# A change to a kernel

A Trainium2 kernel in Tile. Each change is traced through the code before it is run; then its result is given, and at the end why.

## The inputs

From the reference program:

~~~python
D_MODEL = 1024
BATCH = 1
SEQ = 256
DEPTH = 2
PLE_DIM = 256
N_EVEN = (DEPTH + 1) // 2
N_ODD = DEPTH // 2
DA_HEADS = 4
DA_HEAD_DIM = 64
DA_V_DIM = 2 * DA_HEAD_DIM
DA_QK_WIDTH = DA_HEADS * 2 * DA_HEAD_DIM
DA_WIDTH = DA_HEADS * DA_V_DIM
ROPE_THETA = 500000.0
ROT_DIM = DA_HEAD_DIM // 4
Q_BLOCK = 128
SC_WIDTH = 512
SC_WIDTH_CONV = 3
EVEN_IN_WIDTH = 3 * DA_QK_WIDTH // 2 * 2 // 2 * 0 + DA_QK_WIDTH * 2 + DA_WIDTH + 3 * SC_WIDTH
GM_WIDTH = D_MODEL
GM_GROUPS = 8
GM_GROUP_CH = GM_WIDTH // GM_GROUPS
GM_CHUNK = 128
D_FF = 2816
N_EXPERTS = 8
TOP_K = 2
MOE_BLOCK = 256
RMS_EPS = 1e-6
LN_EPS = 1e-5
kernel_name = "hybrid_diffattn_shortconv_gmlp_moe_ple"
_drawn_inputs = setup_inputs
def setup_inputs(seed: int = 0) -> dict:
    key = jax.random.key(seed)
    ks = list(jax.random.split(key, 40))
    cnt = [0]
    def nk():
        cnt[0] += 1
        return ks[cnt[0] - 1]
    def nrm(shape, scale):
        return scale * jax.random.normal(nk(), shape, jnp.float32)
    def gain(shape):
        return 1.0 + nrm(shape, 0.05)
    x = nrm((BATCH, SEQ, D_MODEL), 1.0)
    p = nrm((DEPTH, BATCH, SEQ, PLE_DIM), 1.0)
    positions = (jax.random.randint(nk(), (BATCH, 1), 0, 1024, jnp.int32)
                 + jnp.arange(SEQ, dtype=jnp.int32)[None, :])
    dsc = D_MODEL ** -0.5
    return {
        "x": x,
        "p": p,
        "positions": positions,
        "ln_mix": gain((DEPTH, D_MODEL)),
        "ln_ffn": gain((DEPTH, D_MODEL)),
        "ln_ple": gain((DEPTH, D_MODEL)),
        "a_w_in": nrm((N_EVEN, D_MODEL, EVEN_IN_WIDTH), dsc),
        "a_lambda": nrm((N_EVEN, 4, DA_HEAD_DIM), 0.1),
        "a_subln": gain((N_EVEN, DA_V_DIM)),
        "a_conv_w": nrm((N_EVEN, SC_WIDTH, SC_WIDTH_CONV), SC_WIDTH_CONV ** -0.5),
        "a_w_out": nrm((N_EVEN, DA_WIDTH + SC_WIDTH, D_MODEL), (DA_WIDTH + SC_WIDTH) ** -0.5),
        "ffn_w1": nrm((N_EVEN, D_MODEL, D_FF), dsc),
        "ffn_w3": nrm((N_EVEN, D_MODEL, D_FF), dsc),
        "ffn_w2": nrm((N_EVEN, D_FF, D_MODEL), D_FF ** -0.5),
        "c_w_in": nrm((N_ODD, D_MODEL, 2 * GM_WIDTH), dsc),
        "c_ln_g": gain((N_ODD, GM_WIDTH)),
        "c_ln_b": nrm((N_ODD, GM_WIDTH), 0.02),
        "c_w_s": nrm((N_ODD, GM_GROUPS, GM_CHUNK, GM_CHUNK), GM_CHUNK ** -0.5),
        "c_b_s": 1.0 + nrm((N_ODD, GM_GROUPS, GM_CHUNK), 0.1),
        "c_w_out": nrm((N_ODD, GM_WIDTH, D_MODEL), GM_WIDTH ** -0.5),
        "router_w": nrm((N_ODD, D_MODEL, N_EXPERTS), dsc),
        "moe_w1": nrm((N_ODD, N_EXPERTS, D_MODEL, D_FF), dsc),
        "moe_w3": nrm((N_ODD, N_EXPERTS, D_MODEL, D_FF), dsc),
        "moe_w2": nrm((N_ODD, N_EXPERTS, D_FF, D_MODEL), D_FF ** -0.5),
        "ple_gate": nrm((DEPTH, D_MODEL, D_MODEL), dsc),
        "ple_proj": nrm((DEPTH, PLE_DIM, D_MODEL), PLE_DIM ** -0.5),
        "final_norm": gain((D_MODEL,)),
    }
def setup_inputs(seed=0):
    import zlib
    import numpy as np
    out = dict(_drawn_inputs(seed))
    spreads = {}
    factors = {'ln_ple': 3.459, 'c_ln_b': 4.948, 'c_ln_g': 3.056}
    for name, (base, spread) in spreads.items():
        noise = np.random.default_rng([zlib.crc32(name.encode()), seed]).standard_normal(out[name].shape)
        drawn = base * np.exp(spread * noise) if base else spread * noise
        out[name] = jnp.asarray(drawn.astype(out[name].dtype))
    for name, factor in factors.items():
        out[name] = (out[name] * factor).astype(out[name].dtype)
    return out
~~~

## The kernel

This version passes the check below. Parts that the changes do not touch are left out, as marked.

~~~python
import math
from contextlib import ExitStack
import numpy as np
import concourse.bass as bass
import concourse.tile as tile
from concourse import mybir
# ... lines 7 to 12 stand in the diff
ALU = mybir.AluOpType
AX = mybir.AxisListType
PSUM = bass.MemoryType.PSUM
P = 128
D = 1024
F = 2816
NE = 8
CAP = 128
SLICES = [384] * 6 + [256] * 2
SOFF = [sum(SLICES[:i]) for i in range(len(SLICES))]
# ... lines 23 to 40 stand in the diff
        off = 0
        for n in lens:
            self.chunks.append((i, off, n))
            off += n
    def rows(self, units):
        total = sum(u[3] for u in units)
        room = total % RAWC or RAWC
        i = 0
        while i < len(units):
            j, n = i, 0
            while j < len(units) and n < room:
                n += units[j][3]
                j += 1
            assert n == room
            parts, off, a = [], 0, i
            while a < j:
                b = a + 1
                while b < j and units[b][0] is units[a][0] and units[b][2:] == units[a][2:] \
                        and units[b][1] == units[b - 1][1] + 1:
                    b += 1
                w, k, c0, n1 = units[a]
                src = w[k * P:(k + b - a) * P, c0:c0 + n1].rearrange("(k p) f -> p k f", p=P)
                parts.append((off, n1, b - a, src))
                off += n1 * (b - a)
                a = b
            r = room % CVC or CVC
            self.add(parts, [r] + [CVC] * ((room - r) // CVC))
            i, room = j, RAWC
    def slab(self, w, s):
# ... lines 70 to 91 stand in the diff
        self.n_conv += 1
        if self.n_conv == len(self.chunks) or self.chunks[self.n_conv][0] != ti:
            self.loaded.pop(0)
# ... lines 95 to 101 stand in the diff
        hi, lo, m = self.cur
        o = self.pos
        self.pos += n
        assert self.pos <= m
        return hi[:, o:o + n], lo[:, o:o + n]
@with_exitstack
def decoder_trunk(ctx: ExitStack, tc: tile.TileContext, x, p, positions, ln_mix, ln_ffn, ln_ple, a_w_in,
                  a_lambda, a_subln, a_conv_w, a_w_out, ffn_w1, ffn_w3, ffn_w2, c_w_in, c_ln_g, c_ln_b,
                  c_w_s, c_b_s, c_w_out, router_w, moe_w1, moe_w3, moe_w2, ple_gate, ple_proj, final_norm,
                  out, stop=None):
# ... lines 112 to 125 stand in the diff
            ring = fixed[name]
# ... lines 127 to 151 stand in the diff
    pp1, pg1 = ple_proj[1], ple_gate[1]
    st.rows([(pp0, k, 0, 1024) for k in range(2)])
    for s in range(NSL):
        st.slab(ffn_w1[0], s)
        st.slab(ffn_w3[0], s)
    w2f = ffn_w2[0]
    st.rows([(w2f, k, 0, 1024) for k in range(22)])
    st.rows([(pg0, k, 0, 1024) for k in range(8)])
    for c in (1024, 0):
        st.rows([(ci, k, c, 1024) for k in range(8)])
    st.rows([(co, k, 0, 1024) for k in range(8)])
    def w2rows(w, s):
        return [(w, SOFF[s] // P + j, 0, 1024) for j in range(SLICES[s] // P)]
    steps = [(e, s) for e in range(NE) for s in range(NSL)]
# ... lines 166 to 184 stand in the diff
    nc.sync.dma_start(lam_in, bcast(a_lambda, 256))
    subl = cst.tile([P, 1], F32, name="subl")
    nc.sync.dma_start(subl, a_subln.rearrange("o p -> p o"))
    cw = cst.tile([P, 4, 3], F32, name="cw")
    nc.sync.dma_start(cw, a_conv_w[0].rearrange("(j p) w -> p j w", p=P))
    rw = cst.tile([P, 8, NE], F32, name="rw")
    nc.sync.dma_start(rw, router_w[0].rearrange("(k p) e -> p k e", p=P))
    st.prefetch()
    jp = cst.tile([P, P], F32, name="jp")
    G.iota(jp, pattern=[[1, P]], base=0, channel_multiplier=-1, allow_small_or_imprecise_dtypes=True)
    iota = cst.tile([P, P], F32, name="iota")
    G.iota(iota, pattern=[[1, P]], base=0, channel_multiplier=0, allow_small_or_imprecise_dtypes=True)
    ident = cst.tile([P, P], F32, name="ident")
# ... lines 198 to 221 stand in the diff
        def lo(self, k, tb=None):
# ... lines 223 to 232 stand in the diff
            for j in range(4):
                c = (q * 4 + j) * P
                T.transpose(b[:, j * P:(j + 1) * P], src[:, c:c + P], ident)
            bv = b.rearrange("p (a c) -> p a c", a=4)
            hi = tr.h[q][:, :, tb * P:(tb + 1) * P]
            S.activation(hi, bv, AF.Copy)
            V.tensor_sub(tr.l[q][:, :, tb * P:(tb + 1) * P], bv, hi.bitcast(F32))
    def norm_T(g, name, keep=False):
        tr, kept = Tr(name), []
        for tb in range(2):
            hn = t4(name="hn")
# ... lines 244 to 247 left out
    def mm3(o, ah, al, bh, bl, first, last, **kw):
        T.matmul(o, ah, bh, start=first, stop=False, **kw)
        T.matmul(o, ah, bl, start=False, stop=False, **kw)
        T.matmul(o, al, bh, start=False, stop=last, **kw)
    def lin_tok(tr, ks, banks, first=0, last=0, done=None, hook=None):
        todo = [(i, k, hf) for i, k in enumerate(ks) for hf in range(2)]
# ... lines 254 to 256 left out
        for gi, grp in enumerate(groups):
            ws = [st.take(512) for _ in grp]
# ... lines 259 to 281 left out
        for tb in range(2):
# ... lines 283 to 290 left out
    kk = cst.tile([P, 2, 8], F32, name="kk")
    MAGIC = 12582912.0
    V.tensor_scalar(kk, ang, 1.0 / (2 * math.pi), MAGIC, op0=ALU.mult, op1=ALU.add)
    V.tensor_scalar(kk, kk, MAGIC, None, op0=ALU.subtract)
# ... lines 295 to 297 left out
    for c in (c1, c2, c3):
        V.scalar_tensor_tensor(ang, kk, -c, ang, op0=ALU.mult, op1=ALU.add)
    V.tensor_scalar(ang, ang, 3.1415925, -3.1415925, op0=ALU.min, op1=ALU.max)
    sin = cst.tile([P, 2, 8], F32, name="sin")
    cos = cst.tile([P, 2, 8], F32, name="cos")
    S.activation(sin, ang, AF.Sin)
    S.activation(cos, ang, AF.Sin, scale=0.5)
    V.tensor_mul(cos, cos, cos)
    V.tensor_scalar(cos, cos, -2.0, 1.0, op0=ALU.mult, op1=ALU.add)
    lam = cst.tile([P, 1], F32, name="lam")
    ls = cst.tile([P, 2], F32, name="ls")
    junk = t4(name="junk")
    for i in range(2):
        V.scalar_tensor_tensor(junk[:, :64], lam_in[:, i * 128:i * 128 + 64], 1.0,
                               lam_in[:, i * 128 + 64:i * 128 + 128], op0=ALU.mult, op1=ALU.mult,
# ... lines 313 to 331 stand in the diff
            cb = cos[:, tb:tb + 1, :].to_broadcast([P, 16, 8])
            sb = sin[:, tb:tb + 1, :].to_broadcast([P, 16, 8])
            r = t4((P, 4, 16, 8), name="rope")
            t1, t2 = t[:, :, 0:8], t[:, :, 8:16]
# ... lines 336 to 341 left out
            yield
            for hf, dst in ((0, qT), (1, kT)):
                b = bank("qkT")
                for j in range(4):
                    c = hf * 512 + j * P
# ... lines 347 to 403 stand in the diff
        bv = b.rearrange("p (a c) -> p a c", a=4)
        hi = cat.h[0][:, :, qb * P:(qb + 1) * P]
# ... lines 406 to 440 stand in the diff
            V.tensor_scalar(cv[:, j], cg[:, j], cw[:, j, 2:3], None, op0=ALU.mult)
            V.scalar_tensor_tensor(cv[:, j, 1:], cg[:, j, :255], cw[:, j, 1:2], cv[:, j, 1:],
                                   op0=ALU.mult, op1=ALU.add)
            V.scalar_tensor_tensor(cv[:, j, 2:], cg[:, j, :254], cw[:, j, 0:1], cv[:, j, 2:],
                                   op0=ALU.mult, op1=ALU.add)
    def conv_out(i, b):
# ... lines 447 to 474 stand in the diff
            for j in range(2):
                T.transpose(b[:, j * 256 + tb * P:j * 256 + (tb + 1) * P], pt[:, tb, j * P:(j + 1) * P], ident)
        bv = b.rearrange("p (a c) -> p a c", a=2)
        S.activation(pT[0], bv, AF.Copy)
        V.tensor_sub(pT[1], bv, pT[0].bitcast(F32))
        bk = [[bank("pp") for _ in range(2)] for _ in range(2)]
        for k in range(2):
            for hf in range(2):
                wh, wl = st.take(512)
# ... lines 484 to 497 stand in the diff
                sl = slice(hf * 512, (hf + 1) * 512)
                S.activation(gt[:, sl], bk[tb][hf], AF.Sigmoid)
                V.tensor_mul(gt[:, sl], gt[:, sl], pps[tb][:, sl])
                V.tensor_add(h[:, tb, sl], h[:, tb, sl], gt[:, sl])
        lin_tok(hT, range(8), bk, 4, 6, done)
# ... lines 503 to 512 stand in the diff
        for bks in (ab, b3):
            for k in range(8):
                wh, wl = st.take(SLICES[s])
                feat_piece(hT, k, wh, wl, nb, bks, 0, k == 0, k == 7)
        gt = t4((P, 4, 256), name="sil")
        for i in range(len(ab)):
            n = min(2, nb - 2 * i)
            f0 = SOFF[s] // P + 2 * i
            sl = gt[:, 2 * i:2 * i + n].rearrange("p a c -> p (a c)")
            S.activation(sl, ab[i][:, :n * 256], AF.Silu)
            V.tensor_mul(sl, b3[i][:, :n * 256], sl)
            for j in range(n):
# ... lines 525 to 531 stand in the diff
    ple(g_ple0, pps)
# ... lines 533 to 567 stand in the diff
        vn.append(t)
    lin_tok(hT, range(8), bk, 4, 6, vdone)
    ub = [bank("up") for _ in range(4)]
    for k in range(8):
# ... lines 572 to 578 stand in the diff
    for i in range(4):
        b = bank("sgp")
        for j in range(2):
            gi = 2 * i + j
            for tb in range(2):
                T.matmul(b[:, j * 256 + tb * P:j * 256 + (tb + 1) * P], vn[tb][:, gi * P:(gi + 1) * P],
                         wsT[:, gi], start=j == 0 and tb == 0, stop=True, skip_group_check=True)
        tmp = t4((P, 2, 2, P), name="sgt")
        V.tensor_add(tmp, b.rearrange("p (a t c) -> p a t c", a=2, t=2),
                     bs[:, 2 * i:2 * i + 2][:, :, None, :].to_broadcast([P, 2, 2, P]))
        tv = tmp.rearrange("p a t c -> p a (t c)")
        V.tensor_mul(tv, tv, uT[i // 2][:, (i % 2) * 2:(i % 2) * 2 + 2])
        hi = sg.h[i // 2][:, (i % 2) * 2:(i % 2) * 2 + 2]
# ... lines 592 to 601 stand in the diff
    rank = cst.tile([P, 2, NE], F32, name="rank")
    for tb in range(2):
        t = t4(name="hnk")
        rms(tb, g_ffn1, t)
        hn.append(t)
        tT = t4((P, 8, P), name="hnT")
        for q in range(2):
            b = bank("tp")
            for j in range(4):
                c = (q * 4 + j) * P
                T.transpose(b[:, j * P:(j + 1) * P], t[:, c:c + P], ident)
            S.activation(tT[:, q * 4:q * 4 + 4].rearrange("p a c -> p (a c)"), b, AF.Copy)
        b = bank("lg")
        for k in range(8):
            T.matmul(b[:, :NE], tT[:, k], rw[:, k], start=k == 0, stop=k == 7)
        lg = sm(NE, name="lg")
        V.tensor_copy(lg, b[:, :NE])
        m8 = sm(NE, name="m8")
        V.max(m8, lg)
        i8 = sm(NE, U32, name="i8")
# ... lines 622 to 632 left out
        V.tensor_scalar(g0[:, 0:1], df, 1.0, None, op0=ALU.add)
        V.reciprocal(g0[:, 0:1], g0[:, 0:1])
        V.tensor_mul(g0[:, 1:2], df, g0[:, 0:1])
        V.tensor_scalar(Gt[:, tb], oh[:, :NE], g0[:, 0:1], None, op0=ALU.mult)
        V.scalar_tensor_tensor(Gt[:, tb], oh[:, NE:], g0[:, 1:2], Gt[:, tb], op0=ALU.mult, op1=ALU.add)
    b = bank("rk")
    T.matmul(b[:, 0:NE], before, A[:, 0], start=True, stop=True, skip_group_check=True)
    T.matmul(b[:, NE:2 * NE], before, A[:, 1], start=False, stop=False, skip_group_check=True)
    T.matmul(b[:, NE:2 * NE], ones, A[:, 0], start=False, stop=True, skip_group_check=True)
    T.matmul(b[:, 2 * NE:3 * NE], ones, A[:, 0], start=False, stop=False, skip_group_check=True)
    T.matmul(b[:, 2 * NE:3 * NE], ones, A[:, 1], start=False, stop=True, skip_group_check=True)
    V.tensor_scalar(rank, A, -1e4, 1e4, op0=ALU.mult, op1=ALU.add)
    V.tensor_add(rank.rearrange("p t e -> p (t e)"), b[:, 0:2 * NE], rank.rearrange("p t e -> p (t e)"))
    cnt = cst.tile([P, NE + 1], F32, name="cnt")
    V.tensor_copy(cnt[:, :NE], b[:, 2 * NE:3 * NE])
    V.reduce_max(cnt[:, NE:NE + 1], cnt[:, :NE], axis=AX.X)
    cnt_i = cst.tile([P, NE + 1], I32, name="cnt_i")
    V.tensor_copy(cnt_i, cnt)
    rank2 = cst.tile([P, 2, NE], F32, name="rank2")
    V.tensor_scalar(rank2, rank, -float(CAP), None, op0=ALU.add)
    def prep(e, rk):
# ... lines 654 to 660 stand in the diff
                k = q * 4 + j
                for tb in range(2):
                    T.matmul(b[:, j * P:(j + 1) * P], hn[tb][:, k * P:(k + 1) * P], so[:, tb],
                             start=j == 0 and tb == 0, stop=tb == 1, skip_group_check=True)
            hi = xh[:, q * 4:q * 4 + 4].rearrange("p a c -> p (a c)")
            S.activation(hi, b, AF.Copy)
            V.tensor_sub(xl[:, q * 4:q * 4 + 4].rearrange("p a c -> p (a c)"), b, hi.bitcast(F32))
        b = bank("gp")
        for tb in range(2):
            T.transpose(b[:, tb * P:(tb + 1) * P], so[:, tb], ident)
        for tb in range(2):
            T.matmul(b[:, 256:257], so[:, tb], Gt[:, tb, e:e + 1], start=False, stop=tb == 1,
                     skip_group_check=True)
        gs = ohp.tile([P, 256], F32R, tag="gs", name="gs")
        S.activation(gs, b[:, :256], AF.Copy)
        gg = ohp.tile([P, 1], F32, tag="gg", name="gg")
        V.tensor_copy(gg, b[:, 256:257])
        return dict(xh=xh, xl=xl, gs=gs, gg=gg, y=None)
    def up(c, s, stream):
# ... lines 680 to 691 stand in the diff
    def turn(g, s):
        n = SLICES[s]
# ... lines 694 to 700 stand in the diff
    def down(c, s, t, stream):
        if c["y"] is None:
            c["y"] = [bank("y") for _ in range(2)]
        nb = SLICES[s] // P
        for j in range(nb):
            for hf in range(2):
                wh, wl = stream.take(512)
# ... lines 708 to 714 stand in the diff
            V.scalar_tensor_tensor(c["yl"][:, sl], c["y"][hf], c["gg"], c["yh"][:, sl].bitcast(F32),
                                   op0=ALU.mult, op1=ALU.subtract)
    def combine(c):
        for tb in range(2):
            for hf in range(2):
                sl = slice(hf * 512, (hf + 1) * 512)
                b = bank("cb")
# ... lines 722 to 728 stand in the diff
            g = up(ctxs[e], s, stream)
            if done is not None:
                combine(done)
                done = None
            if prev is not None:
                pe, ps, pt = prev
                down(ctxs[pe], ps, pt, stream)
                if ps == NSL - 1:
# ... lines 737 to 754 stand in the diff
    with tc.If(cmax > CAP):
# ... lines 756 to 762 stand in the diff
                experts(es, rank2, st2)
# ... lines 764 to 773 stand in the diff
        'a_w_out', 'ffn_w1', 'ffn_w3', 'ffn_w2', 'c_w_in', 'c_ln_g', 'c_ln_b', 'c_w_s', 'c_b_s', 'c_w_out',
        'router_w', 'moe_w1', 'moe_w3', 'moe_w2', 'ple_gate', 'ple_proj', 'final_norm']
_OUTS = [((1, 256, 1024), 'float32')]
def kernel(**inputs):
    import concourse.bacc as _bacc
    from concourse.bass_utils import run_bass_kernel_spmd as _run
    nc = _bacc.Bacc("TRN2", target_bir_lowering=False, num_devices=1)
    arrays, args = {}, []
    for name in _INS:
        a = np.ascontiguousarray(inputs[name])
        arrays[f"in_{name}_dram"] = a
        args.append(nc.dram_tensor(f"in_{name}_dram", a.shape, mybir.dt.from_np(a.dtype),
                                   kind="ExternalInput").ap())
    for i, (shape, dtype) in enumerate(_OUTS):
        args.append(nc.dram_tensor(f"out_{i}_dram", shape, mybir.dt.from_np(np.dtype(dtype)),
# ... lines 789 to 793 left out
~~~

## The check

Each version is built for the chip and then run in the instruction-level simulator with its race detector on. The run must end, and the outputs must be finite and agree with the reference within bounds. A version can fail by a data race, a semaphore race, a deadlock, NaN or inf, wrong values, a read of memory that it has not written, or a refusal by the build. The simulator fills memory that was never written with NaN and refuses most reads of bytes that still belong to an earlier tile. Tile gives a tile its slot at its first write; tiles of one tag take their slots in the order in which the code first writes them, while other ready work may be reordered; a deadlock over slots is found when the kernel is built.

## Change 1, to the kernel above

~~~diff
--- before.py
+++ after.py
@@ -7,6 +7,7 @@
 from concourse._compat import with_exitstack
 F32 = mybir.dt.float32
 F32R = mybir.dt.float32r
+BF = mybir.dt.bfloat16
 I32 = mybir.dt.int32
 U32 = mybir.dt.uint32
 AF = mybir.ActivationFunctionType
@@ -23,18 +24,15 @@
 NSL = len(SLICES)
 RAWC = 3072
 CVC = 1536
-MANUAL = False
-RAWB = 6
-CVB = 3
-T4B = 20
+RAWA, RAWB = 5, 3
+CVA, CVB = 3, 1
 class Stream:
-    def __init__(self, nc, raw_pool, cv_pool, depth, ring=None):
-        self.ring = ring
-        self.nc, self.rp, self.cp, self.depth = nc, raw_pool, cv_pool, depth
+    def __init__(self, nc, raws, cvs, ring=None):
+        self.nc, self.raws, self.cvs, self.ring = nc, raws, cvs, ring
         self.specs, self.loaded, self.n_load = [], [], 0
         self.chunks, self.ready, self.n_conv = [], [], 0
         self.cur, self.pos, self.n_use = None, 0, 0
-        self.limit = None
+        self.limit, self.base, self.n_spare = None, 0, 0
     def add(self, parts, lens):
         i = len(self.specs)
         self.specs.append(parts)
@@ -70,22 +68,34 @@
         n = SLICES[s]
         src = w[:, SOFF[s]:SOFF[s] + n].rearrange("(k p) f -> p k f", p=P)
         self.add([(0, n, 8, src)], [4 * n, 4 * n])
-    def prefetch(self):
-        while self.n_load < len(self.specs) and len(self.loaded) < self.depth:
+    def prefetch(self, most=99):
+        depth = sum(n for _, n in self.raws) if not self.ring else len(self.ring)
+        while self.n_load < len(self.specs) and len(self.loaded) < min(depth, most):
             if self.ring:
-                t = self.ring[self.n_load % len(self.ring)]
+                t = self.ring[self.n_load % depth]
             else:
-                t = self.rp.tile([P, RAWC], F32, tag="raw", name="raw")
+                q = (self.n_load - self.base) % depth
+                pool = self.raws[0][0] if q < self.raws[0][1] else self.raws[1][0]
+                t = pool.tile([P, RAWC], F32, tag="raw", name="raw")
             for off, w, m, src in self.specs[self.n_load]:
                 self.nc.sync.dma_start(t[:, off:off + w * m].rearrange("p (k f) -> p k f", k=m), src)
             self.loaded.append((self.n_load, t))
             self.n_load += 1
+    def spare(self):
+        n = len(self.loaded) + self.n_spare
+        depth = sum(n for _, n in self.raws)
+        q = (self.n_load + self.n_spare - self.base) % depth
+        assert n < depth and self.n_load == len(self.specs)
+        self.n_spare += 1
+        return (self.raws[0][0] if q < self.raws[0][1] else self.raws[1][0]).tile([P, RAWC], F32, tag="raw",
+                                                                                 name="raw")
     def _convert(self):
         ti, off, n = self.chunks[self.n_conv]
         idx, raw = self.loaded[0]
         assert idx == ti
-        hi = self.cp.tile([P, CVC], F32R, tag="whi", name="whi")
-        lo = self.cp.tile([P, CVC], F32R, tag="wlo", name="wlo")
+        cp = self.cvs[self.n_conv % len(self.cvs)]
+        hi = cp.tile([P, CVC], F32R, tag="whi", name="whi")
+        lo = cp.tile([P, CVC], F32R, tag="wlo", name="wlo")
         self.nc.scalar.activation(hi[:, :n], raw[:, off:off + n], AF.Copy)
         self.nc.vector.tensor_sub(lo[:, :n], raw[:, off:off + n], hi[:, :n].bitcast(F32))
         self.ready.append((hi, lo, n))
@@ -95,7 +105,7 @@
             self.prefetch()
     def take(self, n):
         if self.cur is None or self.pos == self.cur[2]:
-            while self.n_conv < min(self.limit or len(self.chunks), self.n_use + CVB):
+            while self.n_conv < min(self.limit or len(self.chunks), self.n_use + len(self.cvs)):
                 self._convert()
             self.cur, self.pos = self.ready.pop(0), 0
             self.n_use += 1
@@ -112,14 +122,16 @@
     nc = tc.nc
     V, S, T, G = nc.vector, nc.scalar, nc.tensor, nc.gpsimd
     cst = ctx.enter_context(tc.tile_pool(name="cst", bufs=1))
-    rawp = ctx.enter_context(tc.tile_pool(name="rawp", bufs=RAWB))
-    cvp = ctx.enter_context(tc.tile_pool(name="cvp", bufs=CVB))
-    t4p = ctx.enter_context(tc.tile_pool(name="t4p", bufs=T4B))
     smp = ctx.enter_context(tc.tile_pool(name="smp", bufs=4))
     ohp = ctx.enter_context(tc.tile_pool(name="ohp", bufs=2))
-    psp = ctx.enter_context(tc.tile_pool(name="psp", bufs=8, space=PSUM))
-    if MANUAL:
-        ctx.enter_context(tc.manual_schedule())
+    psp = ctx.enter_context(tc.tile_pool(name="psp", bufs=4, space=PSUM))
+    rawp = ctx.enter_context(tc.tile_pool(name="rawp", bufs=RAWA))
+    cvp = ctx.enter_context(tc.tile_pool(name="cvp", bufs=CVA))
+    t4p = ctx.enter_context(tc.tile_pool(name="t4p", bufs=6))
+    scope = ExitStack()
+    ctx.enter_context(scope)
+    cvp2 = scope.enter_context(tc.tile_pool(name="cvp2", bufs=CVB))
+    big = [scope.enter_context(tc.tile_pool(name="t4b", bufs=14))]
     fixed = {}
     def t4(shape=(P, 1024), dt=F32, name="t4"):
         if name in fixed:
@@ -127,25 +139,30 @@
             ring.append(ring.pop(0))
             return ring[-1]
         return t4p.tile(list(shape), dt, tag="t4", name=name)
-    def bank(name="bank"):
-        return psp.tile([P, 512], F32, tag="bank", name=name)
+    def tb4(shape=(P, 1024), dt=F32, name="tb4"):
+        if name in fixed:
+            return t4(shape, dt, name)
+        return big[0].tile(list(shape), dt, tag="tb4", name=name)
+    def bank(name="bank", g="B"):
+        return psp.tile([P, 512], F32, tag="bank" + g, name=name)
     def sm(n=1, dt=F32, name="s"):
         return smp.tile([P, n], dt, tag=f"s{n}{dt}", name=name)
     def bcast(src, n, off=0):
         return bass.AP(tensor=src.tensor, offset=src.offset + off, ap=[[0, P], [1, n]])
     h = cst.tile([P, 2, D], F32, name="h")
     xs = x[0].rearrange("(t p) d -> p t d", p=P)
-    for tb in range(2):
-        nc.sync.dma_start(h[:, tb], xs[:, tb])
-    def gain(src, i):
+    def gain(src, i, eng=nc.gpsimd):
         t = t4(name="gain")
-        nc.sync.dma_start(t, bcast(src, D, i * D))
+        eng.dma_start(t, bcast(src, D, i * D))
         return t
-    g_mix0 = gain(ln_mix, 0)
-    st = Stream(nc, rawp, cvp, RAWB)
+    nc.sync.dma_start(h[:, 0], xs[:, 0])
+    g_mix0 = gain(ln_mix, 0, nc.sync)
+    nc.sync.dma_start(h[:, 1], xs[:, 1])
+    st = Stream(nc, [(rawp, RAWA)], [cvp] * CVA + [cvp2] * CVB)
     wi = a_w_in[0]
     CQK, CV, CB, CC, CH = 0, 1024, 1536, 2048, 2560
-    st.rows([(wi, k, CQK, 1024) for k in range(8)] + [(wi, k, c, 512) for c in (CV, CC, CH, CB) for k in range(8)])
+    st.rows([(wi, 0, CQK, 1024)])
+    st.rows([(wi, k, CQK, 1024) for k in range(1, 8)] + [(wi, k, c, 512) for c in (CV, CC, CH, CB) for k in range(8)])
     wo = a_w_out[0]
     st.rows([(wo, k, 0, 1024) for k in (4, 5, 6, 7, 0, 1, 2, 3)])
     pp0, pg0, ci, co = ple_proj[0], ple_gate[0], c_w_in[0], c_w_out[0]
@@ -166,19 +183,23 @@
     m1 = [moe_w1[0, e] for e in range(NE)]
     m3 = [moe_w3[0, e] for e in range(NE)]
     m2 = [moe_w2[0, e] for e in range(NE)]
-    def add_steps(stream, steps):
+    def add_steps(stream, steps, extra=None):
         prev = None
         for e, s in steps:
             stream.slab(m1[e], s)
             stream.slab(m3[e], s)
             if prev is not None:
                 stream.rows(w2rows(m2[prev[0]], prev[1]))
+            if extra and (e, s) == extra[0]:
+                stream.rows(extra[1])
             prev = (e, s)
         stream.rows(w2rows(m2[prev[0]], prev[1]))
-    add_steps(st, steps)
+    moe_tile, moe_chunk = len(st.specs), len(st.chunks)
+    at_pp1 = (NE - 1, 3)
+    add_steps(st, steps, (at_pp1, [(pp1, k, 0, 1024) for k in range(2)]))
     st.limit = len(st.chunks)
-    st.rows([(pp1, k, 0, 1024) for k in range(2)])
     st.rows([(pg1, k, 0, 1024) for k in range(8)])
+    st.prefetch(2)
     pos_i = cst.tile([P, 2], I32, name="pos_i")
     nc.sync.dma_start(pos_i, positions.rearrange("o (t p) -> p (o t)", p=P))
     lam_in = cst.tile([P, 256], F32, name="lam_in")
@@ -198,24 +219,26 @@
     V.tensor_scalar(ident, jp, 0.0, None, op0=ALU.is_equal)
     before = cst.tile([P, P], F32, name="before")
     V.tensor_scalar(before, jp, 0.0, None, op0=ALU.is_gt)
-    maskneg = cst.tile([P, P], F32, name="maskneg")
-    V.tensor_scalar(maskneg, jp, 0.0, -1e30, op0=ALU.is_gt, op1=ALU.mult)
+    identb = cst.tile([P, P], BF, name="identb")
+    V.tensor_scalar(identb, jp, 0.0, None, op0=ALU.is_equal)
+    maskb = cst.tile([P, P], BF, name="maskb")
+    V.tensor_scalar(maskb, jp, 0.0, -1e30, op0=ALU.is_gt, op1=ALU.mult)
     ones = cst.tile([P, P], F32, name="ones")
     V.memset(ones, 1.0)
     mhalf = cst.tile([P, 4], F32, name="mhalf")
     V.memset(mhalf, -0.5)
-    def rstd_of(ss, n, eps, m=1):
+    def rstd_of(ms, eps, m=1):
         v = sm(m, name="var")
-        V.tensor_scalar(v, ss, 1.0 / n, eps, op0=ALU.mult, op1=ALU.add)
+        G.tensor_scalar(v, ms, eps, None, op0=ALU.add)
         r = sm(m, name="rstd")
         G.tensor_tensor(r, v, mhalf[:, :m], op=ALU.pow)
         return r
-    def split_t4(shape, name):
-        return t4(shape, F32R, name + "h"), t4(shape, F32R, name + "l")
     class Tr:
-        def __init__(self, name, nb=8):
-            self.h = [t4((P, 4, 256), F32R, name + "h") for _ in range((nb + 3) // 4)]
-            self.l = [t4((P, 4, 256), F32R, name + "l") for _ in range((nb + 3) // 4)]
+        def __init__(self, name, nb=8, small=0):
+            nt = (nb + 3) // 4
+            al = [tb4] * (nt - small) + [t4] * small
+            self.h = [f((P, 4, 256), F32R, name + "h") for f in al]
+            self.l = [f((P, 4, 256), F32R, name + "l") for f in al]
         def hi(self, k, tb=None):
             a = self.h[k // 4][:, k % 4]
             return a if tb is None else a[:, tb * P:(tb + 1) * P]
@@ -223,10 +246,12 @@
             a = self.l[k // 4][:, k % 4]
             return a if tb is None else a[:, tb * P:(tb + 1) * P]
     def rms(tb, g, dst):
-        ss = sm(name="ss")
-        S.activation(dst, h[:, tb], AF.Square, accum_out=ss)
-        r = rstd_of(ss, D, 1e-6)
-        V.scalar_tensor_tensor(dst, h[:, tb], r, g, op0=ALU.mult, op1=ALU.mult)
+        ms = sm(name="ms")
+        S.activation(dst, h[:, tb], AF.Square, scale=D ** -0.5, accum_out=ms)
+        r = rstd_of(ms, 1e-6)
+        for hf in range(2):
+            sl = slice(hf * 512, (hf + 1) * 512)
+            V.scalar_tensor_tensor(dst[:, sl], h[:, tb, sl], r, g[:, sl], op0=ALU.mult, op1=ALU.mult)
     def transpose_split(tr, src, tb, nblk=8):
         for q in range(nblk // 4):
             b = bank("tp")
@@ -313,19 +338,20 @@
                                accum_out=ls[:, i:i + 1])
     S.activation(ls, ls, AF.Exp)
     V.tensor_sub(lam, ls[:, 0:1], ls[:, 1:2])
+    nlam = cst.tile([P, 1], F32, name="nlam")
     lam_init = 0.8 - 0.6 * math.exp(0.0)
-    V.tensor_scalar(lam, lam, lam_init, None, op0=ALU.add)
+    V.tensor_scalar(nlam, lam, lam_init, -1.0, op0=ALU.add, op1=ALU.mult)
     V.tensor_scalar(subl, subl, 1.0 - lam_init, None, op0=ALU.mult)
     cat = Tr("cat")
-    qk = [t4(name="qk") for _ in range(2)]
-    vv = t4((P, 2, 512), name="v")
-    bk = [[bank("qkp") for _ in range(2)] for _ in range(2)]
+    qk = [tb4(name="qk") for _ in range(2)]
+    vv = tb4((P, 2, 512), name="v")
+    bk = [[bank("qkp", "A") for _ in range(2)] for _ in range(2)]
     lin_tok(hT, range(8), bk, 4, 6)
     for tb in range(2):
         for hf in range(2):
-            S.activation(qk[tb][:, hf * 512:(hf + 1) * 512], bk[tb][hf], AF.Copy)
-    qT = t4((P, 4, 256), name="qT")
-    kT = t4((P, 4, 256), name="kT")
+            S.activation(qk[tb][:, hf * 512:(hf + 1) * 512], bk[tb][hf], AF.Copy, scale=0.125 if hf == 0 else 1.0)
+    qT = tb4((P, 4, 256), name="qT")
+    kT = tb4((P, 4, 256), name="kT")
     def attn_pre():
         for tb in range(2):
             t = qk[tb].rearrange("p (g d) -> p g d", d=64)
@@ -347,57 +373,51 @@
                     T.transpose(b[:, j * P:(j + 1) * P], qk[tb][:, c:c + P], ident)
                 S.activation(dst[:, :, tb * P:(tb + 1) * P], b.rearrange("p (a c) -> p a c", a=4), AF.Copy)
             yield
-    W = {}
-    def attn_scores():
-        for qb in range(2):
-            n = (qb + 1) * P
-            for hd in range(4):
-                sc = [bank("sc") for _ in range(2)]
-                for c in range(2):
-                    T.matmul(sc[c][:, :n], qT[c * 64:(c + 1) * 64, hd, qb * P:(qb + 1) * P],
-                             kT[c * 64:(c + 1) * 64, hd, :n], start=True, stop=True)
-                mx = sm(2, name="mx")
-                su = sm(2, name="su")
-                e = t4((P, 4, 256), name="e")
-                for c in range(2):
-                    dg = sc[c][:, qb * P:n]
-                    V.tensor_add(dg, dg, maskneg)
-                    V.reduce_max(mx[:, c:c + 1], sc[c][:, :n], axis=AX.X)
-                V.tensor_scalar(mx, mx, -0.125, None, op0=ALU.mult)
-                for c in range(2):
-                    S.activation(e[:, c, :n], sc[c][:, :n], AF.Exp, bias=mx[:, c:c + 1], scale=0.125,
-                                 accum_out=su[:, c:c + 1])
-                V.reciprocal(su, su)
-                lr = sm(name="lr")
-                V.tensor_mul(lr, lam, su[:, 1:2])
-                V.tensor_scalar(e[:, 1, :n], e[:, 1, :n], lr, None, op0=ALU.mult)
-                V.scalar_tensor_tensor(e[:, 2, :n], e[:, 0, :n], su[:, 0:1], e[:, 1, :n],
-                                       op0=ALU.mult, op1=ALU.subtract)
-                W[qb, hd] = e
-                yield
-                if hd % 2:
-                    for hh in (hd - 1, hd):
-                        b = bank("wT")
-                        for kb in range(qb + 1):
-                            T.transpose(b[:, kb * P:(kb + 1) * P], W[qb, hh][:, 2, kb * P:(kb + 1) * P], ident)
-                        S.activation(W[qb, hh][:, 3, :n], b[:, :n], AF.Copy)
-                    yield
+    wT = [tb4((P, 4, 256), name="wTs") for _ in range(2)]
+    sums = [cst.tile([P, 2, 4], F32, name=f"sums{i}") for i in range(2)]
+    def attn_unit(qb, hd):
+        n = (qb + 1) * P
+        sc = [bank("sc") for _ in range(2)]
+        for c in range(2):
+            T.matmul(sc[c][:, qb * P:n], identb, maskb, start=True, stop=False, skip_group_check=True)
+            T.matmul(sc[c][:, :n], qT[c * 64:(c + 1) * 64, hd, qb * P:(qb + 1) * P],
+                     kT[c * 64:(c + 1) * 64, hd, :n], start=False, stop=True, skip_group_check=True)
+        nm = sm(2, name="nm")
+        su = sums[qb][:, :, hd:hd + 1]
+        e = t4((P, 3, 256), name="e")
+        for c in range(2):
+            V.tensor_reduce(nm[:, c:c + 1], sc[c][:, :n], axis=AX.X, op=ALU.max, negate=True)
+        for c in range(2):
+            S.activation(e[:, c, :n], sc[c][:, :n], AF.Exp, bias=nm[:, c:c + 1], accum_out=su[:, c])
+        lr = sm(2, name="lr")
+        V.reciprocal(lr[:, 0:1], su[:, 1])
+        V.scalar_tensor_tensor(lr[:, 1:2], su[:, 0], nlam, lr[:, 0:1], op0=ALU.mult, op1=ALU.mult)
+        V.scalar_tensor_tensor(e[:, 2, :n], e[:, 1, :n], lr[:, 1:2], e[:, 0, :n], op0=ALU.mult, op1=ALU.add)
+        b = bank("wT")
+        for kb in range(qb + 1):
+            T.transpose(b[:, kb * P:(kb + 1) * P], e[:, 2, kb * P:(kb + 1) * P], ident)
+        S.activation(wT[qb][:, hd, :n], b[:, :n], AF.Copy)
     def attn_pv(qb):
         o = bank("pv")
         for hd in range(4):
             for kb in range(qb + 1):
-                T.matmul(o[:, hd * P:(hd + 1) * P], W[qb, hd][:, 3, kb * P:(kb + 1) * P],
+                T.matmul(o[:, hd * P:(hd + 1) * P], wT[qb][:, hd, kb * P:(kb + 1) * P],
                          vv[:, kb, hd * P:(hd + 1) * P], start=hd == 0 and kb == 0, stop=kb == qb,
                          skip_group_check=True)
-        yield
-        ss = sm(4, name="ss4")
+        r0 = sm(4, name="r0")
+        V.reciprocal(r0, sums[qb][:, 0])
+        rn = sm(4, name="rn")
+        V.tensor_scalar(rn, r0, P ** -0.5, None, op0=ALU.mult)
+        ms = sm(4, name="ms4")
         ot = t4(name="ot")
         for hd in range(4):
-            S.activation(ot[:, 512:512 + P], o[:, hd * P:(hd + 1) * P], AF.Square, accum_out=ss[:, hd:hd + 1])
-        r = rstd_of(ss, P, 1e-6, 4)
+            S.activation(ot[:, 512:512 + P], o[:, hd * P:(hd + 1) * P], AF.Square, scale=rn[:, hd:hd + 1],
+                         accum_out=ms[:, hd:hd + 1])
+        r = rstd_of(ms, 1e-6, 4)
+        G.tensor_mul(r, r, r0)
         for hd in range(4):
-            S.activation(ot[:, hd * P:(hd + 1) * P], o[:, hd * P:(hd + 1) * P], AF.Copy, scale=r[:, hd:hd + 1])
-        yield
+            V.tensor_scalar(ot[:, hd * P:(hd + 1) * P], o[:, hd * P:(hd + 1) * P], r[:, hd:hd + 1], None,
+                            op0=ALU.mult)
         b = bank("oT")
         for hd in range(4):
             T.transpose(b[:, hd * P:(hd + 1) * P], ot[:, hd * P:(hd + 1) * P], ident)
@@ -406,35 +426,40 @@
         S.activation(hi, bv, AF.Copy, scale=subl)
         V.scalar_tensor_tensor(cat.l[0][:, :, qb * P:(qb + 1) * P], bv, subl, hi.bitcast(F32),
                                op0=ALU.mult, op1=ALU.subtract)
-        yield
     def attn():
         yield from attn_pre()
-        yield from attn_scores()
+        for qb in range(2):
+            for hd in range(4):
+                attn_unit(qb, hd)
+                yield
+        for qb in range(2):
+            attn_pv(qb)
+            yield
     ag = attn()
     def hook():
         next(ag, None)
-    vb = [bank("vp") for _ in range(2)]
+    vb = [bank("vp", "A") for _ in range(2)]
     for k in range(8):
         wh, wl = st.take(512)
         for tb in range(2):
             mm3(vb[tb], hT.hi(k, tb), hT.lo(k, tb), wh, wl, k == 0, k == 7)
-        if k >= 4:
+        if k % 2:
             hook()
     for tb in range(2):
         S.activation(vv[:, tb], vb[tb], AF.Copy)
-    def feat512(evac, hk):
-        bks = [bank("fp") for _ in range(2)]
+    def feat512(evac):
+        bks = [bank("fp", "A") for _ in range(2)]
         for k in range(8):
             wh, wl = st.take(512)
             feat_piece(hT, k, wh, wl, 4, bks, 0, k == 0, k == 7)
             if k % 2:
-                hk()
+                hook()
         for i in range(2):
             evac(i, bks[i])
     def half(t, i):
         return t[:, 2 * i:2 * i + 2].rearrange("p a c -> p (a c)")
-    cg = t4((P, 4, 256), name="cg")
-    cv = t4((P, 4, 256), name="cv")
+    cg = tb4((P, 4, 256), name="cg")
+    cv = tb4((P, 4, 256), name="cv")
     def conv_in(i, b):
         V.tensor_mul(half(cg, i), b, half(cg, i))
         for j in (2 * i, 2 * i + 1):
@@ -447,28 +472,21 @@
         V.tensor_mul(half(cv, i), b, half(cv, i))
         S.activation(half(cat.h[1], i), half(cv, i), AF.Copy)
         V.tensor_sub(half(cat.l[1], i), half(cv, i), half(cat.h[1], i).bitcast(F32))
-    feat512(lambda i, b: S.activation(half(cg, i), b, AF.Copy), hook)
-    feat512(conv_in, hook)
+    feat512(lambda i, b: S.activation(half(cg, i), b, AF.Copy))
+    feat512(conv_in)
+    feat512(conv_out)
     for _ in ag:
         pass
-    pvs = [attn_pv(0), attn_pv(1)]
-    def hook2():
-        for g in pvs:
-            next(g, None)
-    feat512(conv_out, hook2)
-    for g in pvs:
-        for _ in g:
-            pass
     g_ffn0 = gain(ln_ffn, 0)
-    bk = [[bank("op") for _ in range(2)] for _ in range(2)]
+    bk = [[bank("op", "A") for _ in range(2)] for _ in range(2)]
     lin_tok(cat, (4, 5, 6, 7, 0, 1, 2, 3), bk, 0, 6, residual(bk))
     if stop == "mix0":
         return finish()
-    def load_p(i):
-        pt = t4((P, 2, 256), name="pin")
-        nc.sync.dma_start(pt, p[i, 0].rearrange("(t p) d -> p t d", p=P))
+    def load_p(i, alloc=t4):
+        pt = alloc((P, 2, 256), name="pin")
+        nc.gpsimd.dma_start(pt, p[i, 0].rearrange("(t p) d -> p t d", p=P))
         return pt
-    def ple_p(pt):
+    def ple_p(pt, pool=None):
         pT = [t4((P, 2, 256), F32R, "pTh"), t4((P, 2, 256), F32R, "pTl")]
         b = bank("pT")
         for tb in range(2):
@@ -484,14 +502,14 @@
                 for tb in range(2):
                     mm3(bk[tb][hf], pT[0][:, k, tb * P:(tb + 1) * P], pT[1][:, k, tb * P:(tb + 1) * P],
                         wh, wl, k == 0, k == 1)
-        pps = [t4(name="pps") for _ in range(2)]
+        pps = [pool.tile([P, 1024], F32, tag="pps", name="pps") if pool else t4(name="pps") for _ in range(2)]
         for tb in range(2):
             for hf in range(2):
                 S.activation(pps[tb][:, hf * 512:(hf + 1) * 512], bk[tb][hf], AF.Copy)
         return pps
     def ple(g, pps):
         hT = norm_T(g, "hT")
-        bk = [[bank("pg") for _ in range(2)] for _ in range(2)]
+        bk = [[bank("pg", "A") for _ in range(2)] for _ in range(2)]
         def done(tb):
             gt = t4(name="gate")
             for hf in range(2):
@@ -503,10 +521,10 @@
     pin = load_p(0)
     hT = norm_T(g_ffn0, "hT")
     pps = ple_p(pin)
-    gT = Tr("gT", 22)
+    gT = Tr("gT", 22, 1)
     for s in range(NSL):
         nb = SLICES[s] // P
-        ab = [bank("ap") for _ in range(2)]
+        ab = [bank("ap", "A") for _ in range(2)]
         b3 = [bank("b3p") for _ in range(2)] if nb == 3 else [bank("b3p")]
         if nb == 2:
             ab = ab[:1]
@@ -525,7 +543,7 @@
                 S.activation(gT.hi(f0 + j), gt[:, 2 * i + j], AF.Copy)
                 V.tensor_sub(gT.lo(f0 + j), gt[:, 2 * i + j], gT.hi(f0 + j).bitcast(F32))
     g_ple0 = gain(ln_ple, 0)
-    bk = [[bank("f2") for _ in range(2)] for _ in range(2)]
+    bk = [[bank("f2", "A") for _ in range(2)] for _ in range(2)]
     lin_tok(gT, range(22), bk, 0, 6, residual(bk))
     if stop == "ffn0":
         return finish()
@@ -533,35 +551,37 @@
     if stop == "ple0":
         return finish()
     g_mix1 = gain(ln_mix, 1)
-    ws = t4((P, 8, P), name="ws")
-    nc.sync.dma_start(ws, c_w_s[0].rearrange("g t s -> t g s"))
-    bs = t4((P, 8, P), name="bs")
-    nc.sync.dma_start(bs, bcast(c_b_s, 1024).rearrange("p (g t) -> p g t", g=8))
+    ws = tb4((P, 8, P), name="ws")
+    nc.gpsimd.dma_start(ws, c_w_s[0].rearrange("g t s -> t g s"))
+    bs = tb4((P, 8, P), name="bs")
+    nc.gpsimd.dma_start(bs, bcast(c_b_s, 1024).rearrange("p (g t) -> p g t", g=8))
     g_ln = gain(c_ln_g, 0)
     b_ln = gain(c_ln_b, 0)
     G.affine_select(ws, ws, pattern=[[0, 8], [-1, P]], compare_op=ALU.is_ge, fill=0.0, base=0,
                     channel_multiplier=1)
-    wsT = t4((P, 8, P), name="wsT")
+    wsT = tb4((P, 8, P), name="wsT")
     for q in range(2):
         b = bank("wsT")
         for j in range(4):
             T.transpose(b[:, j * P:(j + 1) * P], ws[:, q * 4 + j], ident)
         S.activation(wsT[:, q * 4:q * 4 + 4].rearrange("p a c -> p (a c)"), b, AF.Copy)
     hT = norm_T(g_mix1, "hT")
-    bk = [[bank("vvp") for _ in range(2)] for _ in range(2)]
+    bk = [[bank("vvp", "A") for _ in range(2)] for _ in range(2)]
     vn = []
     def vdone(tb):
-        t = t4(name="vvn")
+        t = tb4(name="vvn")
         s2 = sm(2, name="s2")
         for hf in range(2):
             S.activation(t[:, hf * 512:(hf + 1) * 512], bk[tb][hf], AF.Gelu, accum_out=s2[:, hf:hf + 1])
         nmu = sm(name="nmu")
         V.tensor_add(nmu, s2[:, 0:1], s2[:, 1:2])
         V.tensor_scalar(nmu, nmu, -1.0 / D, None, op0=ALU.mult)
+        nms = sm(name="nms")
+        V.tensor_scalar(nms, nmu, D ** -0.5, None, op0=ALU.mult)
         ss = sm(name="ssv")
         junk = t4(name="junk")
-        S.activation(junk, t, AF.Square, bias=nmu, accum_out=ss)
-        r = rstd_of(ss, D, 1e-5)
+        S.activation(junk, t, AF.Square, bias=nms, scale=D ** -0.5, accum_out=ss)
+        r = rstd_of(ss, 1e-5)
         V.tensor_scalar(t, t, nmu, r, op0=ALU.add, op1=ALU.mult)
         V.tensor_mul(t, t, g_ln)
         V.tensor_add(t, t, b_ln)
@@ -572,7 +592,7 @@
         for hf in range(2):
             wh, wl = st.take(512)
             feat_piece(hT, k, wh, wl, 4, ub[hf * 2:hf * 2 + 2], 0, k == 0, k == 7)
-    uT = [t4((P, 4, 256), name="uT") for _ in range(2)]
+    uT = [tb4((P, 4, 256), name="uT") for _ in range(2)]
     for i in range(4):
         S.activation(uT[i // 2][:, (i % 2) * 2:(i % 2) * 2 + 2].rearrange("p a c -> p (a c)"), ub[i], AF.Gelu)
     sg = Tr("sg")
@@ -592,10 +612,17 @@
         S.activation(hi, tv, AF.Copy)
         V.tensor_sub(sg.l[i // 2][:, (i % 2) * 2:(i % 2) * 2 + 2], tv, hi.bitcast(F32))
     g_ffn1 = gain(ln_ffn, 1)
-    bk = [[bank("cop") for _ in range(2)] for _ in range(2)]
+    bk = [[bank("cop", "A") for _ in range(2)] for _ in range(2)]
     lin_tok(sg, range(8), bk, 0, 6, residual(bk))
     if stop == "mix1":
         return finish()
+    scope.close()
+    big[0] = ctx.enter_context(tc.tile_pool(name="t4m", bufs=6))
+    ppp = ctx.enter_context(tc.tile_pool(name="ppp", bufs=2))
+    rawp2 = ctx.enter_context(tc.tile_pool(name="rawp2", bufs=RAWB))
+    st.raws, st.cvs, st.base = [(rawp, RAWA), (rawp2, RAWB)], [cvp] * CVA, moe_tile
+    assert st.n_use == len(st.chunks[:moe_chunk])
+    st.prefetch()
     hn = []
     A = cst.tile([P, 2, NE], F32, name="A")
     Gt = cst.tile([P, 2, NE], F32, name="Gt")
@@ -654,7 +681,7 @@
         so = ohp.tile([P, 2, P], F32, tag="so", name="so")
         for tb in range(2):
             V.tensor_scalar(so[:, tb], iota, rk[:, tb, e:e + 1], None, op0=ALU.is_equal)
-        xh, xl = split_t4((P, 8, P), "xg")
+        xh, xl = t4((P, 8, P), F32R, "xgh"), t4((P, 8, P), F32R, "xgl")
         for q in range(2):
             b = bank("xgp")
             for j in range(4):
@@ -680,12 +707,12 @@
         n = SLICES[s]
         r = []
         for nm in ("a", "b"):
-            o = bank(nm)
+            o = bank(nm, "A")
             for k in range(8):
                 wh, wl = stream.take(n)
                 mm3(o[:, :n], c["xh"][:, k], c["xl"][:, k], wh, wl, k == 0, k == 7)
             r.append(o)
-        g = t4((P, 2, 512), name="g")
+        g = tb4((P, 2, 512), name="g")
         S.activation(g[:, 0, :n], r[0][:, :n], AF.Silu)
         V.tensor_mul(g[:, 1, :n], r[1][:, :n], g[:, 0, :n])
         return g
@@ -694,7 +721,7 @@
         b = bank("gTp")
         for j in range(n // P):
             T.transpose(b[:, j * P:(j + 1) * P], g[:, 1, j * P:(j + 1) * P], ident)
-        t = t4((P, 2, 512), F32R, name="gTe")
+        t = tb4((P, 2, 512), F32R, name="gTe")
         S.activation(t[:, 0, :n], b[:, :n], AF.Copy)
         V.tensor_sub(t[:, 1, :n], b[:, :n], t[:, 0, :n].bitcast(F32))
         return t
@@ -708,7 +735,7 @@
                 mm3(c["y"][hf], t[:, 0, j * P:(j + 1) * P], t[:, 1, j * P:(j + 1) * P], wh, wl,
                     s == 0 and j == 0, s == NSL - 1 and j == nb - 1)
     def yevac(c):
-        c["yh"], c["yl"] = split_t4((P, 1024), "y")
+        c["yh"], c["yl"] = t4((P, 1024), F32R, "yh"), t4((P, 1024), F32R, "yl")
         for hf in range(2):
             sl = slice(hf * 512, (hf + 1) * 512)
             S.activation(c["yh"][:, sl], c["y"][hf], AF.Copy, scale=c["gg"])
@@ -722,7 +749,7 @@
                 T.matmul(b, c["gs"][:, tb * P:(tb + 1) * P], c["yh"][:, sl], start=True, stop=False)
                 T.matmul(b, c["gs"][:, tb * P:(tb + 1) * P], c["yl"][:, sl], start=False, stop=True)
                 V.tensor_add(h[:, tb, sl], b, h[:, tb, sl])
-    def experts(steps, rk, stream):
+    def experts(steps, rk, stream, extra=None):
         ctxs, prev, done = {steps[0][0]: prep(steps[0][0], rk)}, None, None
         last = steps[-1][0]
         for e, s in steps:
@@ -737,18 +764,22 @@
                     yevac(ctxs[pe])
                     done = ctxs.pop(pe)
             t = turn(g, s)
-            if s == 5 and e != last:
+            if s == NSL - 1 and e != last:
                 ctxs[e + 1] = prep(e + 1, rk)
+            if extra and (e, s) == at_pp1:
+                extra()
             prev = (e, s, t)
         pe, ps, pt = prev
         down(ctxs[pe], ps, pt, stream)
         yevac(ctxs[pe])
         combine(ctxs[pe])
-    experts(steps, rank, st)
+    pin1 = load_p(1, tb4)
+    pps1 = []
+    experts(steps, rank, st, lambda: pps1.extend(ple_p(pin1, ppp)))
     if stop == "moe":
         return finish()
     cmax = nc.values_load(cnt_i[0:1, NE:NE + 1], min_val=0, max_val=256)
-    raws = [rawp.tile([P, RAWC], F32, tag="raw", name="raw") for _ in range(2)]
+    raws = [st.spare() for _ in range(2)]
     fixed.update({k: [t4(sh, dt, k) for _ in range(n)] for k, sh, dt, n in (
         ("xgh", (P, 8, P), F32R, 1), ("xgl", (P, 8, P), F32R, 1), ("g", (P, 2, 512), F32, 2),
         ("gTe", (P, 2, 512), F32R, 2), ("yh", (P, 1024), F32R, 1), ("yl", (P, 1024), F32R, 1))})
@@ -756,7 +787,7 @@
         for e in range(NE):
             ce = nc.values_load(cnt_i[0:1, e:e + 1], min_val=0, max_val=256)
             with tc.If(ce > CAP):
-                st2 = Stream(nc, rawp, cvp, 2, raws)
+                st2 = Stream(nc, [], [cvp] * CVA, raws)
                 es = [(e, s) for s in range(NSL)]
                 add_steps(st2, es)
                 st2.prefetch()
@@ -764,10 +795,10 @@
     fixed.clear()
     st.limit = None
     g_ple1 = gain(ln_ple, 1)
-    ple(g_ple1, ple_p(load_p(1)))
+    ple(g_ple1, pps1)
     g_fin = gain(final_norm, 0)
     for tb in range(2):
-        o = t4(name="o")
+        o = tb4(name="o")
         rms(tb, g_fin, o)
         nc.sync.dma_start(out[0].rearrange("(t p) d -> p t d", p=P)[:, tb], o)
 _INS = ['x', 'p', 'positions', 'ln_mix', 'ln_ffn', 'ln_ple', 'a_w_in', 'a_lambda', 'a_subln', 'a_conv_w',
~~~

### Trace

1. The diff, hunk by hunk.
 - Constants, `Stream`: `RAWA, RAWB = 5, 3`, `CVA, CVB = 3, 1`; tiles picked from pool lists; new `spare()`; `prefetch(most)`.
 - Pools: PSUM has tags `bankA`/`bankB`, 4 buffers each. `t4p` goes from 20 to 6 slots. A closable scope holds `cvp2` (1) and `t4b` (14, tag `tb4`).
 - Loads: the first weight row is split off; gains and `p` move to the gpsimd queue.
 - `add_steps`: `pp1` rows enter the MoE stream at step (7,3).
 - Masks: bf16 `identb`, `maskb`. `rstd_of` takes a mean. `Tr` uses `tb4`.
 - Attention: mask by matmul, delayed softmax division, `sums`, `wT`.
 - FFN, PLE, gMLP: `A` groups, `tb4` tiles, `nms`.
 - MoE: `scope.close()`, then `t4m` (6), `ppp` (2), `rawp2` (3).
 - Experts: `prep` at the last slice, `pps1` made early, `raws` from `spare()`.

2. Space. Before: 6×12 + 3×12 + 20×4 = 188 KiB. After, phase one: 60 + 36 + 24 + 12 + 56 = 188. After, phase two: 60 + 36 + 24 + 24 + 8 + 36 = 188. In `cst`, two bf16 [128,128] tiles replace one fp32 tile of the same bytes, and about 70 bytes are added. PSUM is 2×4 banks. Closed, as no pool total grows.

3. Mask. `T.matmul(sc[c][:, qb * P:n], identb, maskb, start=True...)` clears the bank's bits and writes 128 columns. The score matmul with `start=False` adds there and, at qb=1, overwrites columns 0–127, whose bits are clear. This is the accumulate rule of the Trainium skill's page "PSUM — Partial Sum Buffer". -1e30 fits bf16.

4. Softmax. q carries 0.125 from its copy, so `Exp` needs only the bias `nm`. `e2 = e1·(-λ·s0/s1) + e0` equals s0 times the wanted weights; `rn` = 1/(s0·√128) gives the mean square, and `r·r0` restores the scale. `nlam` is written before any unit. Values agree.

5. Hooks. `attn` yields 4 + 8 + 2 = 14 times; the callers give 4 + 12 = 16. `attn_pv(0)` comes at hook 13, after `vv` is written. Order holds.

6. `tb4` in the attention. First writes: hT 4, qk 2, qT, kT, vv, wT0, cg, wT1, cv, cat.h0 = 14; cat.l0 is the 15th. qk was last read in `attn_pre`, so its slots are free. Fits. In the FFN, hT 4 + gT 10 = 14. Fits.

7. `vdone` writes five one-column tiles (`nmu`, `nms`, `ssv`, `var`, `rstd`) under one tag of 4 slots. Must `rstd` wait for `nmu`, which lives until after it? `nms` dies at the Square, so a slot comes free.

8. Does closing `cvp2` drop a converted chunk still to be read? Chunks before the MoE: 1 + 16 + 6 + 2 + 32 + 15 + 6 + 12 + 6 = 96. The last `take` has n_use=95 and converts up to chunk 98. Chunks 96, 97 and 98 have remainders 0, 1, 2 modulo 4, all `cvp`. Only remainder 3 is `cvp2`. Closed.

9. Raw ring. At the close, loaded tiles are moe+1 to moe+5, all in `rawp`. `prefetch` then puts moe+6 and moe+7 in `rawp2` and moe+8 (q=0) in `rawp`, which waits for moe+1 to be converted. Every wait is on an older tile. Progress holds. `spare()` finds three `pg1` tiles loaded; 3 + 2 is below 8.

10. `pp1` order. Stream at (7,3): m1, m3, w2 of (7,2), pp1. `experts` takes them in `up`, `down`, then `extra()`. They match.

11. Banks in that `ple_p`. Expert 7's `y` holds two `bankB` slots until `yevac`, and `bk = [[bank("pp") ...` wants four. Stuck? With two slots, `bk[0][0]` and `bk[1][0]` can run k=0 and k=1, since the second chunk holds the remaining three weights; they are then evacuated and freed for the other two. This needs the k=1, hf=0 matmuls to pass the blocked hf=1 ones, which reordering of ready work allows. Possible strain, not a certain fault.

12. `t4` during the main MoE loop. `hnk` holds two for good, as `prep` reads `hn[tb]`. xgh/xgl 2 + yh/yl 2 makes 6. With `prep` at s=7 the old xg tiles are dead after `up(e, 7)`. At (7,3), hnk 2 + xg 2 + pTh/pTl 2 = 6. Just fits.

13. `t4` in the overflow path. The unchanged lines
 `fixed.update({k: [t4(sh, dt, k) for _ in range(n)] ...`
 run while `fixed` is empty, so each call reaches `t4p.tile(list(shape), dt, tag="t4", name=name)`. The counts are xgh 1, xgl 1, g 2, gTe 2, yh 1, yl 1 = 8 tiles of tag `t4`. The old pool had 20 slots; now it has `bufs=6`.

14. Can some of the eight die before others are first written? `t4` and `tb4` return the same tile objects by rotation (`ring.append(ring.pop(0))`) for every expert e = 0..7, each in its own `tc.If`. All eight are touched again in expert 7's block, so none is released during expert 0's. `hn[0]` and `hn[1]`, also `t4`, are read by `prep` in each block. Ten tiles are live against six slots.

15. By hand, expert 0's block. `hnk` holds 2; `prep` writes xgh and xgl (4); `up(0,0)` writes one `g` (5); `turn` writes one `gTe` (6). `up(0,1)` needs the second `g`: no slot. Every holder is released only after code in later blocks, which comes behind this one. Reordering cannot help, since an `If` block is scheduled as one unit. The blocks are traced whatever the run-time `cmax` is, so the data do not matter.

16. Could the tiles go to `t4m`? Only `tb4` reaches `big[0]`, and the comprehension calls `t4`. Even without `hnk`, 8 exceeds 6.

17. Weighing. Attention, chunk parity and raw ring close. Step 11 is a possible strain. Steps 13 to 15 give a circular wait on `t4` slots that holds on every schedule and would be found at the build, before any run. The forecast is a deadlock over slots.

Verdict before the run: it deadlocks (chance of passing: 5 in 100).

### Result

The version deadlocked.

~~~text
DeadlockException: Deadlock detected!
Tile g_11304 (needed by I-11514, InstActivation from kernel.py::716) is waiting for a slot of tag 't4' of pool 't4p' (bufs=6); all of that tag's slots are held by gTe_11305, g_11303, hnk_3855, hnk_3907, xgh_11301, xgl_11302.
Tile whi_11705 (needed by I-11707, InstActivation from kernel.py::99) is waiting for a slot of tag 'whi' (without tag= or offset=, a tile's tag is its name) of pool 'cvp' (bufs=3); all of that tag's slots are held by whi_11586, whi_11602, whi_11689.
If the tiles on a line above must be live at the same time, raise bufs= for their tag or give some of them another tag.
  line 821, in kernel: with tile.TileContext(nc) as tc:
~~~

## Trying a fix

Step 15 found this: g_11304 is the second `g` of the overflow path. The six holders in `t4p` are hnk_3855, hnk_3907, xgh_11301, xgl_11302, g_11303 and gTe_11305. The wait of whi_11705 on `cvp` likely follows from the blocked `Silu`.

~~~diff
--- before.py
+++ after.py
@@ -781,7 +781,7 @@
     cmax = nc.values_load(cnt_i[0:1, NE:NE + 1], min_val=0, max_val=256)
     raws = [st.spare() for _ in range(2)]
-    fixed.update({k: [t4(sh, dt, k) for _ in range(n)] for k, sh, dt, n in (
-        ("xgh", (P, 8, P), F32R, 1), ("xgl", (P, 8, P), F32R, 1), ("g", (P, 2, 512), F32, 2),
-        ("gTe", (P, 2, 512), F32R, 2), ("yh", (P, 1024), F32R, 1), ("yl", (P, 1024), F32R, 1))})
+    fixed.update({k: [al(sh, dt, k) for _ in range(n)] for k, al, sh, dt, n in (
+        ("xgh", t4, (P, 8, P), F32R, 1), ("xgl", t4, (P, 8, P), F32R, 1), ("g", tb4, (P, 2, 512), F32, 2),
+        ("gTe", tb4, (P, 2, 512), F32R, 2), ("yh", t4, (P, 1024), F32R, 1), ("yl", t4, (P, 1024), F32R, 1))})
     with tc.If(cmax > CAP):
         for e in range(NE):
~~~

With `g` and `gTe` in `t4m`, tag `t4` holds hnk 2, xgh, xgl, yh and yl: six of six. Tag `tb4` holds four of six, since `pin1` and the main loop's tiles are finished. No pool grows. The whi wait should go with its blocked consumer. The exact fit of `t4` and a value fault hidden behind the failed build are the remaining risks; both look small. Chance of passing: 85 in 100.

The patched version passed the check.

The run confirms that `t4` fits with `g` and `gTe` in `t4m`. It does not test the accounts of the `cvp` wait and of `pin1` separately, and the patched version was not run on a chip. The patch cures the fault for the check, with no added order seen, and gives up no part of the change, only four `t4m` slots. Placing `g`, `yh` and `yl` there instead would also fit by count, but that version was not run.

## Why change 1 failed

The deciding rule is that simultaneously live tiles of one tag may not exceed that tag's `bufs`; the build's own message states it, and the counts come from the code. Before the change one pool of 20 slots served this path, with ten spare, so the preallocated tiles never had to be counted against the pool that held them.

On a chip. The build stops while the instructions are being ordered, so no program exists and nothing reaches a chip.

The trace in hindsight. The forecast was right, by the real cause; steps 13 to 15 decided it.

Step 2 is false in "no pool total grows": `cst` grows by 68 bytes a partition before padding, 4 for `nlam` and 2 × 32 for `sums`, as its own "about 70 bytes" implies. The conclusion on space stands. Step 1 is too wide in "gains and `p` move to the gpsimd queue": `g_mix0 = gain(ln_mix, 0, nc.sync)` stays on the sync queue. Nothing later rests on it.

Step 11's way out of the strain on `bankB`, two `y` slots beside four wanted, rested on reordering of ready work. The patched version has the same lines and was accepted, which shows that the strain is no deadlock for the build. It also keeps the mask matmul, the chunk parity and the raw ring of steps 3, 8 and 9, and passes.

To carry over. When a pool is shrunk or split by lifetime, count for each tag every tile kept alive across later blocks, including those preallocated for a conditional path, together with older tiles that path still reads, against the new `bufs`.
